# A change to a kernel

A Trainium2 kernel in raw Bass. Each change is traced through the code before it is run; then its result is given, and at the end why.

## The inputs

From the reference program:

~~~python
D_MODEL = 1024
BATCH = 1
SEQ = 256
DEPTH = 1
MEM_LEN = 256
RMS_EPS = 1e-6
SB_HEADS = 16
SB_HEAD_DIM = 64
SB_WIDTH = SB_HEADS * SB_HEAD_DIM
SB_BLOCK = 128
SSM_EXPAND = 2
SSM_INNER = SSM_EXPAND * D_MODEL
SSM_HEAD_DIM = 64
SSM_HEADS = SSM_INNER // SSM_HEAD_DIM
SSM_GROUPS = 4
SSM_STATE = 128
SSM_CONV = 4
SSM_CHUNK = 128
SSM_CONV_DIM = SSM_INNER + 2 * SSM_GROUPS * SSM_STATE
XA_HEADS = 4
XA_HEAD_DIM = D_MODEL // XA_HEADS
FFN_HIDDEN = ((8 * D_MODEL + 767) // 768) * 256
IN_SIZES = (SB_WIDTH, SB_WIDTH, SB_WIDTH, SSM_INNER, SSM_CONV_DIM, SSM_HEADS, D_MODEL, D_MODEL)
IN_WIDTH = 3 * SB_WIDTH + SSM_INNER + SSM_CONV_DIM + SSM_HEADS + 2 * D_MODEL
DEPTH_2 = 2
N_MIXERS = 3
HEAD_DIM = 64
N_MIX_HEADS = 12
MIX_WIDTH = N_MIX_HEADS * HEAD_DIM
N_MEM_HEADS = 4
MEM_WIDTH = N_MEM_HEADS * HEAD_DIM
OUT_WIDTH = MIX_WIDTH + MEM_WIDTH
Q_BLOCK = 128
MLA_Q_RANK = 256
MLA_KV_RANK = 128
MLA_NOPE_DIM = 64
MLA_ROPE_DIM = 32
MLA_V_DIM = 64
ROPE_THETA = 10000.0
def setup_inputs(seed=0):
    out = dict(first_inputs(seed))
    for name, value in second_inputs(seed + 1).items():
        if name != "x":
            out[name + "_2"] = value
    return out
def setup_inputs(seed=0):
    import zlib
    import numpy as np
    out = dict(_drawn_inputs(seed))
    spreads = {}
    factors = {'conv_b': 5.692,
     'g_ssm_norm': 3.977,
     'g_post_mix': 3.158,
     'g_pre_xa': 4.147,
     'g_mem': 2.731,
     'g_post_xa': 3.94,
     'g_pre_ffn': 3.745,
     'g_post_ffn': 5.345,
     'norm_mix_2': 3.481,
     'mem_norm_2': 8.0,
     'mem_q_gain_2': 8.0,
     'mem_k_gain_2': 8.0,
     'fox_q_gain_2': 8.0,
     'fox_k_gain_2': 8.0,
     'mla_qa_norm_2': 8.0,
     'mla_kva_norm_2': 5.242,
     'mla_q_gain_2': 8.0,
     'mla_k_gain_2': 8.0,
     'ffn_conv_b_2': 8.0}
    for name, (base, spread) in spreads.items():
        noise = np.random.default_rng([zlib.crc32(name.encode()), seed]).standard_normal(out[name].shape)
        drawn = base * np.exp(spread * noise) if base else spread * noise
        out[name] = jnp.asarray(drawn.astype(out[name].dtype))
    for name, factor in factors.items():
        out[name] = (out[name] * factor).astype(out[name].dtype)
    return out
~~~

## The kernel

This version passes the check below. Parts that the changes do not touch are left out, as marked.

~~~python
from contextlib import ExitStack
import math
import concourse.bass as bass
from concourse import mybir
F32 = mybir.dt.float32
F32R = mybir.dt.float32r
I32 = mybir.dt.int32
ALU = mybir.AluOpType
ACT = mybir.ActivationFunctionType
AX = mybir.AxisListType.X
P = 128
SEQ = 256
MT = SEQ // P
D = 1024
KD = D // P
# ... lines 16 to 19 left out
SB_HEADS, SB_DIM = 16, 64
STICK = SB_HEADS // 2
SSM_INNER, SSM_HEADS, SSM_HD, SSM_GROUPS, SSM_STATE = 2048, 32, 64, 4, 128
# ... lines 23 to 25 left out
XA_HEADS, XA_DIM = 4, 256
FFN = 2816
FT = FFN // P
C_Q, C_K, C_V, C_Z = 0, D, 2 * D, 3 * D
# ... lines 30 to 40 left out
FOX_GROUPS = [8, 0, 4]
FOX_ORDER = [6, 7, 4, 5, 0, 1, 2, 3]
Q_RANK, KV_RANK, ROPE = 256, 128, 32
QK = HD + ROPE
# ... lines 45 to 50 stand in the diff
         ("z0", ""), ("z1", ""), ("z2", ""), ("z3", ""), ("gs0", "a"), ("gs1", "a"),
         ("ssm0", "v"), ("ssm1", "v"), ("mix0", "av"), ("mix1", "av"),
         ("kx0", "av"), ("kx1", "av"), ("vx0", "av"), ("vx1", "av"), ("qx0", "av"), ("qx1", "av"),
         ("xo0", "av"), ("xo1", "av"), ("kv2", "av"),
         ("fmq", "av"), ("fvf", "av"), ("fu0", "av"), ("fu1", "av"), ("fu2", "av"), ("fv0", "av"),
# ... lines 56 to 66 left out
    def __init__(self, nc, ctx, name, known, unit=1):
        self.sem = ctx.enter_context(nc.semaphore(name))
        self.name, self.unit, self.n, self.counts = name, unit, 0, {}
        self.known = known.get(name)
    def at(self, *key):
        assert key not in self.counts, (self.name, key)
        self.n += 1
        self.counts[key] = self.n * self.unit
        return self.sem, self.unit
    def by(self, *key):
        return self.sem, self.unit if self.known is None else self.known[key]
class Kernel:
    def __init__(self, nc, ctx, ins, out, known):
        self.nc, self.ctx, self.ins, self.out = nc, ctx, ins, out
# ... lines 81 to 84 left out
    def memory(self):
        nc = self.nc
        self.top = -(-nc.sbuf_base // 64) * 64
        self.raw = self.sb("raw", [P, SLOTS, PIECE])
        self.w_hi = self.sb("w_hi", [P, SLOTS, PIECE], F32R)
        self.w_lo = self.sb("w_lo", [P, SLOTS, PIECE], F32R)
        self.X_both = self.sb("x", [P, 2, KD, SEQ], F32R)
        self.X = [self.X_both[:, part, :, :] for part in range(2)]
# ... lines 93 to 98 stand in the diff
            self.sb(name, [P, P]) for name in ("ident", "ones", "upto", "beyond", "neg_from", "neg_ones", "strict", "causal"))
        self.half_neg = self.sb("half_neg", [P, 64])
        self.cols = self.sb("cols", [P, 5 * P])
        self.small = self.sb("small", [P, 16])
# ... lines 103 to 114 left out
        self.psum_a, self.psum_b, self.psum_c = (
            self.ctx.enter_context(nc.psum_tensor(n, [P, w], F32)) for n, w in (("psum_a", 1024), ("psum_b", 1024), ("psum_c", 2048)))
# ... lines 117 to 127 left out
        at = self.top = -(-self.top // 128) * 128
        self.merged = self.put("merged", [P, KD, SEQ], at)
        self.q_t = self.put("q_t", [P, KD, SEQ], at + 8192)
        self.k_t = self.put("k_t", [P, KD, SEQ], at + 16384)
# ... lines 132 to 138 left out
        self.late = self.put("late", [P, 2, GW], self.memory_kv_at)
        self.gated = self.put("gated", [P, 2, MT, GW], at + 34048)
        self.kx = self.put("kx", [P, KD, SEQ], at)
        self.vx = self.put("vx", [P, MT, D], at + 8192)
        self.mem = self.put("mem", [P, MT, D], at + 16384)
# ... lines 144 to 146 left out
        self.qx = self.put("qx", [P, KD, SEQ], at + 16384)
# ... lines 148 to 195 left out
    def sb(self, name, shape, dt=F32):
        tensor = self.nc.alloc_sbuf_tensor_at(name, shape, dt, offset=self.top)
        self.top += -(-4 * math.prod(shape[1:]) // 32) * 32
        return tensor
    def put(self, name, shape, offset, dt=F32):
        return self.nc.alloc_sbuf_tensor_at(name, shape, dt, offset=offset)
    def weights(self):
        ins = self.ins
        win = ins["w_in"][0]
# ... lines 205 to 208 left out
        def block(key, mat, k0, nk, col, n):
            view = mat.rearrange("(k p) n -> p k n", p=P)
            piece(key, (0, nk, n, view[:, k0:k0 + nk, col:col + n]))
        def halves(unit, mat, col, n=512, k0=0, first=0):
            for h in range(2):
                block((unit, first + h), mat, k0 + 4 * h, 4, col, n)
        def square(unit, mat, col=0):
            for c in range(2):
                halves(f"{unit}{c}", mat, col + 512 * c)
        def ffn(tag, gu, dn):
# ... lines 219 to 225 left out
                gate_up(h)
                down(h - 1)
            for h in (FT - 2, FT - 1):
# ... lines 229 to 236 stand in the diff
        halves("dt", win, C_DT, SSM_HEADS)
        square("bc", win, C_XBC + SSM_INNER)
        for c in range(4):
            halves(f"xs{c}", win, C_XBC + 512 * c)
        for c in range(4):
            halves(f"z{c}", win, C_Z + 512 * c)
        square("gs", win, C_GS)
        for c in range(2):
            for h in range(2):
                halves(f"ssm{c}", ins["w_br_ssm"][0], 512 * c, k0=KD * h, first=2 * h)
# ... lines 247 to 255 stand in the diff
        block(("kv2", 0), ins["w_mem_kv_2"], 0, KD, 0, MEM_W)
        ffn("ffn", ins["w_gu"][0], ins["w_down"][0])
        fox = ins["fox_w_in_2"][0]
        block(("kv2", 1), ins["w_mem_kv_2"], 0, KD, MEM_W, MEM_W)
# ... lines 260 to 267 left out
        for layer in range(2):
# ... lines 269 to 275 left out
            for half in (1, 0):
                for c in range(2):
                    block(("out", layer, c, half), ins["w_out_2"][layer], 4 * half, 4, 512 * c, 512)
            ffn(f"ffn{layer}", ins["ffn_w_up_2"][layer], ins["ffn_w_down_2"][layer])
        self.bank = {name: (self.psum_a, self.psum_b)[j % 2] for j, (name, _) in enumerate(UNITS)}
        self.bank["z2"] = self.bank["xo0"] = self.bank["kv2"] = self.psum_a
# ... lines 282 to 289 stand in the diff
            at += n
        self.n_cols = at
        assert at <= 5 * P
    def semaphores(self, known):
        def new(name, unit=1):
# ... lines 295 to 301 left out
        self.rounded, self.split, self.used = new("rounded"), new("split"), new("used")
# ... lines 303 to 305 left out
        self.out_act, self.out_dve = new("out_act"), new("out_dve")
# ... lines 307 to 360 left out
def sync_program(k):
    sp = k.nc.sync
    for m, c in PARTS:
        sp.dma_start(k.res[:, m, part(c)], k.ins["x"][0, m * P:(m + 1) * P, part(c)]).then_inc(*k.x_in[m, c].at("x"))
    for p, (key, parts) in enumerate(k.pieces):
        s = p % SLOTS
        if p >= SLOTS:
            sp.wait_ge(*k.split.by(*k.pieces[p - SLOTS][0]))
        if p == 0:
            _, nk, n, src = parts[0]
            dst = k.raw[:, s, 0:nk * n].rearrange("p (k n) -> p k n", n=n)
            sp.dma_start(dst[:, 0:2, :], src[:, 0:2, :]).then_inc(*k.arrived_first.at())
            sp.dma_start(dst[:, 2:4, :], src[:, 2:4, :]).then_inc(*k.arrived[s].at(*key, 0))
            continue
        for off, nk, n, src in parts:
            dst = k.raw[:, s, 0:nk * n].rearrange("p (k n) -> p k n", n=n)[:, :, off:off + src.shape[2]]
            sp.dma_start(dst, src).then_inc(*k.arrived[s].at(*key, off))
def act_split(k, n=2):
    act = k.nc.scalar
    for p in range(k.act_split_at, min(k.act_split_at + n, len(k.pieces))):
        (key, parts), s = k.pieces[p], p % SLOTS
        size = parts[0][1] * parts[0][2]
        act.wait_ge(*k.arrived[s].by(*key, parts[-1][0]))
        if p >= SLOTS:
            act.wait_ge(*k.used.by(*k.pieces[p - SLOTS][0]))
        act.activation(k.w_hi[:, s, 0:size], k.raw[:, s, 0:size], ACT.Copy).then_inc(*k.rounded.at(*key))
    k.act_split_at += n
def dve_split(k, n=2):
    dve = k.nc.vector
    for p in range(k.dve_split_at, min(k.dve_split_at + n, len(k.pieces))):
        (key, parts), s = k.pieces[p], p % SLOTS
        size = parts[0][1] * parts[0][2]
        dve.wait_ge(*k.rounded.by(*key))
        dve.tensor_tensor(k.w_lo[:, s, 0:size], k.raw[:, s, 0:size], k.w_hi[:, s, 0:size].bitcast(F32),
                          ALU.subtract).then_inc(*k.split.at(*key))
    k.dve_split_at += n
def dve_split_part(k, j, of):
    dve, s = k.nc.vector, k.dve_split_at % SLOTS
    key, parts = k.pieces[k.dve_split_at]
    n = parts[0][1] * parts[0][2]
    at = slice(n * j // of, n * (j + 1) // of)
# ... lines 402 to 404 left out
    if j == of - 1:
        t.then_inc(*k.split.at(*key))
        k.dve_split_at += 1
def quarter_of(k, p, h):
    key, parts = k.pieces[p]
# ... lines 410 to 413 left out
    key, s, at = quarter_of(k, k.act_split_at, h)
# ... lines 415 to 422 left out
    key, s, at = quarter_of(k, k.dve_split_at, h)
# ... lines 424 to 432 left out
def piece_of(k, key, nk, n):
    s = k.place[key] % SLOTS
    return [w[:, s, 0:nk * n].rearrange("p (k n) -> p k n", n=n) for w in (k.w_hi, k.w_lo)]
def pe_bank(k, unit):
    pe = k.nc.tensor
    before, engines = k.before.get(unit, ("", ""))
    if "a" in engines:
        pe.wait_ge(*k.out_act.by(before))
    if "v" in engines:
        pe.wait_ge(*k.out_dve.by(before))
def pe_first(k, unit, tag):
    pe, ps = k.nc.tensor, k.bank[unit]
    for j in range(2):
        w = piece_of(k, (unit, j), 4, 512)
        for kt in range(4):
            kk = 4 * j + kt
            pe.wait_ge(*(k.split.by(unit, j) if kt == QUARTERS - 1 else k.split_part.by(unit, j, kt)))
            pe.wait_ge(*k.lo_made.by(tag, kk))
# ... lines 451 to 456 left out
def pe_turned(k, unit, act_in, pieces=(0, 1), k0=0, first=True, last=True, after=None, late=False):
    pe, ps = k.nc.tensor, k.bank[unit]
    for half, j in enumerate(pieces):
        pe.wait_ge(*k.split.by(unit, j))
        w = piece_of(k, (unit, j), 4, 512)
        for kt in range(4):
            kk = half * 4 + kt
            if after:
                pe.wait_ge(*k.lo_made.by(after, kk))
            for c in range(4):
                mm = three(k, ps[:, c * SEQ:(c + 1) * SEQ], [x[:, kt, c * P:(c + 1) * P] for x in w],
                           [x[:, k0 + kk, :] for x in act_in], first and kk == 0 and c % 2 == 0, last and kk == 7)
# ... lines 469 to 474 stand in the diff
    w = piece_of(k, key, 4, n)
    for kt in range(4):
        kk = half * 4 + kt
        if after:
            pe.wait_ge(*k.lo_made.by(after, kk))
# ... lines 480 to 483 left out
def pe_natural(k, unit, act_in, n=512, after=None):
    for half in range(2):
        pe_natural_half(k, k.bank[unit], (unit, half), act_in, n, half, after)
def act_copy_out(k, unit, dst, scale=1.0):
    act, ps = k.nc.scalar, k.bank[unit]
    act.wait_ge(*k.used.by(unit, 1))
    act.activation(dst, tiles_of(ps[:, 0:512], dst.shape[1]), ACT.Copy, scale=scale).then_inc(*k.out_act.at(unit))
def dve_copy_out(k, unit, dst, scale=1.0):
    dve, ps = k.nc.vector, k.bank[unit]
    dve.wait_ge(*k.used.by(unit, 1))
    dve.tensor_scalar(dst, tiles_of(ps[:, 512:1024], dst.shape[1]), scale, None, ALU.mult).then_inc(*k.out_dve.at(unit))
def act_norm(k, tag, src, which=0):
    at = 8 + 4 * which
    k.nc.scalar.activation(k.junk_rows[:, 0, :], src[:, 0, :], ACT.Square, accum_out=k.squares[:, at:at + 1]).then_inc(*k.norm_sq_act.at(tag))
def dve_norm_sums(k, tag, src, which=0):
    dve, at = k.nc.vector, 8 + 4 * which
# ... lines 500 to 506 left out
    pool, at = k.nc.gpsimd, 8 + 4 * which
# ... lines 508 to 510 left out
    dve, at = k.nc.vector, 8 + 4 * which
    dve.wait_ge(*k.norm_root.by(tag))
    dve.tensor_scalar(k.normed_rows[:, 1, :], src[:, 1, :], k.squares[:, at + 3:at + 4], None, ALU.mult).then_inc(*k.scaled_dve.at(tag))
def act_norm_scale(k, tag, src, which=0):
    act, at = k.nc.scalar, 8 + 4 * which
    act.wait_ge(*k.norm_root.by(tag))
    act.activation(k.normed_rows[:, 0, :], src[:, 0, :], ACT.Copy, scale=k.squares[:, at + 2:at + 3]).then_inc(*k.scaled_act.at(tag))
def quarter(k, j):
    return k.psum_c[:, 512 * (j % 4):512 * (j % 4) + SEQ]
def pe_turn(k, tag, tiles=range(KD)):
# ... lines 521 to 524 left out
    for j in tiles:
        ps = quarter(k, j)
        if j >= 4:
            pe.wait_ge(*k.lo_made.by(tag, j - 4))
# ... lines 529 to 531 left out
def pe_turn_by(k, tag, src, diagonal, kd):
    pe = k.nc.tensor
    for j in range(kd):
        ps = quarter(k, j)
        for m in range(MT):
            mm = pe.matmul(ps[:, m * P:(m + 1) * P], src[:, m, j * P:(j + 1) * P], diagonal[:, m, :], start=m == 0, stop=True,
                           skip_group_check=True)
        mm.then_inc(*k.turned.at(tag, j))
def act_turn(k, tag, dst, gain, kd=KD, k_to=0, quarters=False, split_after=None):
    act = k.nc.scalar
    for j in range(kd):
        act.wait_ge(*k.turned.by(tag, j))
        act.activation(dst[0][:, k_to + j, :], quarter(k, j), ACT.Copy,
                       scale=k.cols[:, gain + j:gain + j + 1]).then_inc(*k.hi_made.at(tag, j))
# ... lines 546 to 549 left out
def dve_turn(k, tag, dst, gain, kd=KD, k_to=0, quarters=False, splits={}):
    dve = k.nc.vector
    for j in range(kd):
# ... lines 553 to 555 left out
        dve.scalar_tensor_tensor(out=dst[1][:, k_to + j, :], in0=quarter(k, j), scalar=k.cols[:, gain + j:gain + j + 1],
                                 in1=dst[0][:, k_to + j, :].bitcast(F32), op0=ALU.mult, op1=ALU.subtract).then_inc(*k.lo_made.at(tag, j))
        if j in splits:
            dve_split_quarter(k, splits[j], True)
def part(c):
# ... lines 561 to 632 left out
        mm = pe.transpose(quarter(k, j)[:, m * P:(m + 1) * P], k.normed_rows[:, m, j * P:(j + 1) * P], k.ident[:])
# ... lines 634 to 738 left out
    act.activation(ps[1], ps[1], ACT.Square, accum_out=sums[1]).then_inc(*k.out_act.at(unit))
# ... lines 740 to 746 left out
    for unit in units:
# ... lines 748 to 762 left out
    pool, ins = k.nc.gpsimd, k.ins
# ... lines 764 to 790 left out
        for at in range(0, P, ROPE):
# ... lines 792 to 815 left out
        mm = pe.transpose(ps[:, j * P:j * P + n], k.stage[0:n, j, :], k.ident[0:n, 0:n])
# ... lines 817 to 835 left out
        mm = pe.matmul(z[:, b, SEQ:384], k.k_t[r, j, P:SEQ], k.q_t[r, j, P:SEQ], start=False, stop=False, skip_group_check=True)
# ... lines 837 to 844 left out
        mm = pe.matmul(z[:, b, SEQ:384], k.neg_from[:], L[:, SEQ:384], start=False, stop=True, skip_group_check=True)
# ... lines 846 to 868 left out
def act_stick_output(k, j):
    act = k.nc.scalar
    act.wait_ge(*k.stick_o.by(j))
    act.activation(k.Y[0][:, j, :], stick_o(k, j), ACT.Copy).then_inc(*k.stick_hi.at(j))
# ... lines 873 to 887 left out
        dve.scalar_tensor_tensor(out=d, in0=d, scalar=3.0e38, in1=strict, op0=ALU.min, op1=ALU.mult).then_inc(*k.stick_wm.at(j, b))
def dve_stick_output(k, j):
    dve = k.nc.vector
    dve.wait_ge(*k.stick_hi.by(j))
# ... lines 892 to 898 stand in the diff
    pe_stick_scores(k, 0)
    pe_stick_scores(k, 1)
    next(gates)
    next(gates)
    pe_stick_weights(k, 0)
    for j in range(1, STICK - 1):
# ... lines 905 to 908 left out
        if j == 1:
            k.nc.tensor.wait_ge(*k.out_act.by("v1"))
            k.nc.tensor.wait_ge(*k.out_dve.by("v1"))
# ... lines 912 to 922 left out
def pe_turned_tail(k):
    pe, ps = k.nc.tensor, k.bank["att0"]
    pe.wait_ge(*k.split.by("att0", 1))
    w = piece_of(k, ("att0", 1), 4, 512)
    for kt in range(4):
# ... lines 928 to 968 left out
def pe_gate_tiles(k):
    pe = k.nc.tensor
    for unit in ("ga0", "ga1"):
        if unit == "ga1":
            pe.wait_ge(*k.out_act.by("ga0"))
        for half in range(2):
            pe.wait_ge(*k.split.by(unit, half))
# ... lines 976 to 984 left out
def act_gate_out(k, c):
    act, ps = k.nc.scalar, k.bank[f"ga{c}"]
    act.wait_ge(*k.used.by(f"ga{c}", 1))
    act.activation(k.merged[:, 4 * c:4 * c + 2, :], tiles_of(ps[:, 0:512], 2), ACT.Copy)
    act.activation(k.merged[:, 4 * c + 2:4 * c + 4, :], tiles_of(ps[:, 512:1024], 2), ACT.Copy).then_inc(*k.out_act.at(f"ga{c}"))
def act_gates(k):
    act = k.nc.scalar
    act.wait_ge(*k.out_act.by("ga1"))
# ... lines 993 to 995 left out
def act_gate(k, unit, dst, c):
    act, ps = k.nc.scalar, k.bank[unit]
    act.wait_ge(*k.used.by(unit, 1))
    act.activation(dst[:, 4 * c:4 * c + 2, :], tiles_of(ps[:, 0:512], 2), ACT.Sigmoid)
    act.activation(dst[:, 4 * c + 2:4 * c + 4, :], tiles_of(ps[:, 512:1024], 2), ACT.Sigmoid).then_inc(*k.out_act.at(unit))
def dve_att(k, c):
    unit = f"att{c}"
    dve, ps = k.nc.vector, k.bank[unit]
# ... lines 1004 to 1013 left out
def pe_dt(k):
    pe, ps = k.nc.tensor, k.bank["dt"]
    for half in range(2):
        pe.wait_ge(*k.split.by("dt", half))
        hi, lo = piece_of(k, ("dt", half), 4, SSM_HEADS)
        for kt in range(4):
# ... lines 1020 to 1028 left out
        mm = pe.transpose(dt_turn_bank(k)[:, SSM_HEADS * m:SSM_HEADS * (m + 1)], dt_rows(k)[:, m * P:(m + 1) * P],
                          k.ident[0:SSM_HEADS, 0:SSM_HEADS])
# ... lines 1031 to 1041 left out
    dve, ps = k.nc.vector, k.bank["dt"]
# ... lines 1043 to 1060 left out
    at = k.col_of[name] + tap * (XBC // P) + j
    return k.cols[:, at:at + 1]
def act_conv_first(k, unit, u, tile):
    act, ps = k.nc.scalar, k.bank[unit]
    act.wait_ge(*k.used.by(unit, 1))
    for j in range(4):
        t = act.activation(k.conv[:, u, j, :], ps[:, j * SEQ:(j + 1) * SEQ], ACT.Identity,
                           scale=conv_col(k, "conv_w", 3, tile + j), bias=conv_col(k, "conv_b", 0, tile + j))
# ... lines 1069 to 1076 left out
    dve, ps = k.nc.vector, k.bank[unit]
# ... lines 1078 to 1131 left out
        unit = f"z{g}"
        ps = k.bank[unit]
# ... lines 1134 to 1149 left out
        unit = f"gs{c}"
# ... lines 1151 to 1167 left out
def pe_ssd_scores(k, g):
# ... lines 1169 to 1176 left out
    for c in range(MT):
        mm = pe.matmul(cb[:, P * c:P * c + P], k.b_t[:, g, P * c:P * c + P], k.c_t[:, g, P * c:P * c + P], start=c == 0, stop=True,
                       skip_group_check=True)
# ... lines 1180 to 1278 left out
        at = 512 * c + (4 * q + h) * SSM_HD
        mm = pe.matmul(k.psum_c[:, at:at + SSM_HD], k.rows[:, g % 2, 2 * c + q, h, :], k.xc[:, g % 2, c, 4 * q + h, :],
                       start=q == 0 and h == 0, stop=True, skip_group_check=True)
# ... lines 1282 to 1410 left out
    unit, act, u = f"z{g}", k.nc.scalar, g % 2
# ... lines 1412 to 1417 left out
    unit, dve, u = f"z{g}", k.nc.vector, g % 2
# ... lines 1419 to 1462 left out
    at = k.col_of["g_ssm_norm"] + g * 4 + j
# ... lines 1464 to 1468 left out
        (hi, _), src, gain = z_part(k, g, j)
        act.activation(hi, src, ACT.Copy, scale=gain).then_inc(*k.z_hi.at(g, j))
def dve_z_turn(k, g):
    dve = k.nc.vector
    for bank in range(2):
# ... lines 1474 to 1479 left out
    pe, unit = k.nc.tensor, f"ssm{c}"
# ... lines 1481 to 1486 left out
        for kt in range(4):
# ... lines 1488 to 1491 left out
def dve_ssm_merge(k, c):
    unit, dve = f"ssm{c}", k.nc.vector
    dve.wait_ge(*k.used.by(unit, 3))
    dve.wait_ge(*k.out_act.by(f"gs{c}"))
    for j in range(2):
        tiles = slice(4 * c + 2 * j, 4 * c + 2 * j + 2)
        g, m = k.gate_s[:, tiles, :], k.merged[:, tiles, :]
        t = dve.tensor_tensor(g, tiles_of(k.bank[unit][:, 512 * j:512 * j + 512], 2), g, ALU.mult)
        t.then_inc(*(k.out_dve.at(unit) if j else k.merge_made.at(c, 0)))
        dve.wait_ge(*(k.out_dve.by(unit) if j else k.merge_made.by(c, 0)))
        dve.tensor_tensor(g, g, m, ALU.add).then_inc(*k.merge_made.at(c, j, "sum"))
        dve.wait_ge(*k.merge_hi.by(c, j))
        dve.tensor_tensor(k.X[1][:, tiles, :], g, k.X[0][:, tiles, :].bitcast(F32), ALU.subtract).then_inc(*k.merge_lo.at(c, j))
def act_ssm_merge(k, c):
    act = k.nc.scalar
    for j in range(2):
        tiles = slice(4 * c + 2 * j, 4 * c + 2 * j + 2)
        act.wait_ge(*k.merge_made.by(c, j, "sum"))
        act.activation(k.X[0][:, tiles, :], k.gate_s[:, tiles, :], ACT.Copy).then_inc(*k.merge_hi.at(c, j))
# ... lines 1511 to 1523 left out
    for dst, turn in ((k.rotary[:, 1, :, :], 0.0), (k.rotary[:, 0, :, :], 0.25)):
# ... lines 1525 to 1528 left out
        for part in two_pi:
# ... lines 1530 to 1553 left out
    for m, (lo, hi) in enumerate(row_parts(causal)):
# ... lines 1555 to 1561 left out
    for m, (lo, hi) in enumerate(row_parts(causal)):
        act.activation(prob[:, b, lo:hi], sc[:, lo:hi], ACT.Exp, bias=peak[:, b, m:m + 1],
                       accum_out=total[:, b, m:m + 1]).then_inc(*k.exped.at(i, b, m))
def dve_normalize(k, i, b, prob, total, causal):
# ... lines 1566 to 1569 left out
    for m, (lo, hi) in enumerate(row_parts(causal)):
        dve.tensor_scalar(prob[:, b, lo:hi], prob[:, b, lo:hi], total[:, b, m:m + 1], None, ALU.mult).then_inc(*k.normed.at(i, b, m))
def pe_turn_prob(k, i, b, prob, causal):
    pe, ps = k.nc.tensor, k.psum_c[:, 512 * b:512 * b + 512]
    pe.wait_ge(*k.normed.by(i, b, 1))
    for j, at in enumerate([0, P, SEQ] if causal else [0, SEQ, P, SEQ + P]):
        mm = pe.transpose(ps[:, j * P:(j + 1) * P], prob[:, b, at:at + P], k.ident[:])
    mm.then_inc(*k.p_turned.at(i, b))
def act_turn_prob(k, i, b, prob_t, causal):
    act, n = k.nc.scalar, 384 if causal else 512
    act.wait_ge(*k.p_turned.by(i, b))
    act.activation(prob_t[:, b, 0:n], k.psum_c[:, 512 * b:512 * b + n], ACT.Copy).then_inc(*k.p_in.at(i, b))
# ... lines 1582 to 1588 left out
def turned_tiles(k, unit, act_in, half):
    pe, ps = k.nc.tensor, k.bank[unit]
    pe.wait_ge(*k.split.by(unit, half))
    w = piece_of(k, (unit, half), 4, 512)
    for kt in range(4):
        kk = 4 * half + kt
        for c in range(4):
            mm = three(k, ps[:, c * SEQ:(c + 1) * SEQ], [x[:, kt, c * P:(c + 1) * P] for x in w], [x[:, kk, :] for x in act_in],
                       kk == 0 and c % 2 == 0, kk == 7)
        if kt == 3:
            mm.then_inc(*k.used.at(unit, half))
# ... lines 1600 to 1606 stand in the diff
        tiles = range(4 * i + 2 * b, 4 * i + 2 * b + 2)
        if i:
            pe.wait_ge(*k.exped.by(("xa", i - 1), b, 1))
        for m in range(MT):
# ... lines 1611 to 1613 left out
        mm.then_inc(*k.scored.at(("xa", i), b))
def pe_cross_turn(k, i):
    for b in range(2):
        if i:
            k.nc.tensor.wait_ge(*k.p_in.by(("xa", i - 1), b))
        pe_turn_prob(k, ("xa", i), b, k.xa_p, False)
def pe_cross_weigh(k, i):
    pe, key = k.nc.tensor, ("xa", i)
    pe.wait_ge(*k.out_act.by(f"vx{i}"))
    pe.wait_ge(*k.out_dve.by(f"vx{i}"))
    for b in range(2):
        pe.wait_ge(*k.p_in.by(key, b))
        if i:
            pe.wait_ge(*k.o_lo.by(("xa", i - 1), b))
# ... lines 1628 to 1631 left out
def pe_cross(k):
    pe = k.nc.tensor
    take(turned_tiles(k, "qx1", k.X, 0), 4)
    pe_cross_scores(k, 0)
    qx1 = turned_tiles(k, "qx1", k.X, 1)
# ... lines 1637 to 1641 left out
    for b in range(2):
        pe.wait_ge(*k.o_lo.by(("xa", 0), b))
    take(natural_tiles(k, k.bank["xo0"], ("xo0", 0), k.X, 512, 0, 4, 0, KD), 4)
    pe_cross_turn(k, 1)
    for b in range(2):
        pe.wait_ge(*k.exped.by(("xa", 1), b, 1))
# ... lines 1648 to 1651 left out
    for b in range(2):
        pe.wait_ge(*k.o_lo.by(("xa", 1), b))
# ... lines 1654 to 1657 left out
    kt = 4 * i + 2 * b
# ... lines 1659 to 1662 left out
        key = ("xa", i)
# ... lines 1664 to 1677 left out
    act, key = k.nc.scalar, ("xa", i)
    for b in range(2):
        (hi, _), o = cross_out(k, i, b)
# ... lines 1681 to 1684 left out
        key = ("xa", i)
# ... lines 1686 to 1695 left out
def dve_cross_out(k, i):
    dve, key = k.nc.vector, ("xa", i)
    for b in range(2):
        (hi, lo), o = cross_out(k, i, b)
        dve.wait_ge(*k.o_hi.by(key, b))
        dve.tensor_tensor(lo, o, hi.bitcast(F32), ALU.subtract).then_inc(*k.o_lo.at(key, b))
def ffn_ps(k, h):
    return (k.psum_a, k.psum_b)[h % 2]
def pe_gate_up_first(k, ps, w, after):
    pe = k.nc.tensor
    pe.wait_ge(*k.hi_made.by(after, 0))
    for j in range(2):
        hi, lo = (x[:, 0, j * P:(j + 1) * P] for x in w)
# ... lines 1709 to 1711 left out
    for j in range(2):
        pe.matmul(ps[:, 512 * j + SEQ:512 * j + 512], w[0][:, 0, j * P:(j + 1) * P], k.X[1][:, 0, :], start=False, stop=False,
                  skip_group_check=True)
    pe_turn_late(k, after, 0)
def pe_gate_up(k, tag, h, after=None):
    pe, ps, key = k.nc.tensor, ffn_ps(k, h), (tag, "gu", h)
# ... lines 1718 to 1723 left out
    for kt in range(1 if after else 0, KD):
        if after:
            pe.wait_ge(*k.lo_made.by(after, kt))
        hi, lo = ([x[:, kt, j * P:(j + 1) * P] for j in range(2)] for x in w)
# ... lines 1728 to 1736 left out
    pe, u, key = k.nc.tensor, h % 2, (tag, "dn", h)
# ... lines 1738 to 1749 left out
    pe, u, key = k.nc.tensor, h % 2, (tag, "dn", h)
# ... lines 1751 to 1756 left out
        mm = three(k, k.psum_c[:, D * m + 512 * n:D * m + 512 * n + 512], [x[:, u, m * P:(m + 1) * P] for x in k.hid],
                   [x[:, 512 * n:512 * n + 512] for x in w], False, True)
# ... lines 1759 to 1763 left out
    ps, at = ((b, 0), (b, 512), (c, 0), (c, D), (c, 512), (c, D + 512))[j % 6]
# ... lines 1765 to 1836 left out
    at = k.col_of[name] + (layer * 6 + tap * 2 + j if name == "ffn_conv_w_2" else layer * 2 + j) * FT + h
# ... lines 1838 to 1852 left out
def dve_hidden(k, tag, h, layer):
    dve, u, ps = k.nc.vector, h % 2, ffn_ps(k, h)
    halves = h != FT - 3
# ... lines 1856 to 1954 left out
        key = ("out", layer, c, 0)
        mm = three(k, (k.psum_a, k.psum_b)[c][:, 512 * m:512 * m + 512], [y[:, kt, m * P:(m + 1) * P] for y in k.Y],
                   [x[:, kt, :] for x in piece_of(k, key, 4, 512)], False, True)
# ... lines 1958 to 2007 left out
def act_fox_rows(k, unit, m):
    act, ps = k.nc.scalar, k.bank[unit]
    dst, n, _ = fox_rows(k, unit)
# ... lines 2011 to 2017 left out
def dve_fox_rows(k, unit):
    dve, ps = k.nc.vector, k.bank[unit]
    dst, n, _ = fox_rows(k, unit)
# ... lines 2021 to 2032 left out
def pool_fox_rows(k, unit):
    pool = k.nc.gpsimd
    dst, n, at = fox_rows(k, unit)
# ... lines 2036 to 2147 left out
def pe_fox_scores(k, n):
# ... lines 2149 to 2153 left out
    for m, (lo, hi) in enumerate(x.parts):
        for b in range(2):
            r = slice(64 * b, 64 * b + 64)
            mm = pe.matmul(x.score[b][:, lo:hi], x.queries[r, P * m:P * m + P], x.keys[r, 0:hi - lo], start=m == 0, stop=x.memory,
                           skip_group_check=True)
# ... lines 2159 to 2167 left out
    for b in range(2):
        pe.matmul(diagonal_of(x.score[b]), k.ident_r[:], k.causal_r[:].unsqueeze(1).to_broadcast([P, 2, P]), start=False, stop=True,
                  skip_group_check=True).then_inc(*k.scored.at(x.key, b))
# ... lines 2171 to 2249 left out
def natural_tiles(k, ps, key, act_in, n, k0, nk, first, count, rounds=False, after=None, part_of=None, quarters=False, by_rows=False):
# ... lines 2251 to 2255 left out
    for kt in range(nk):
# ... lines 2257 to 2260 left out
        if after:
# ... lines 2262 to 2267 left out
            for m in range(MT):
                mm = pe.matmul(ps[:, m * 512:m * 512 + n], act_in[1][:, kk, m * P:(m + 1) * P], w[0][:, kt, :], start=False, stop=kk == last,
                               skip_group_check=True)
# ... lines 2271 to 2702 left out
def pe_lat_rope(k, g):
# ... lines 2704 to 2706 left out
    before = ("mla", 2 * g + 1)
# ... lines 2708 to 2749 left out
def pe_lat_scores(k, n):
# ... lines 2751 to 2757 left out
    for m, (lo, hi) in enumerate(x.parts):
        for b in range(2):
            r = slice(64 * b, 64 * b + 64)
            mm = pe.matmul(x.score[b][:, lo:hi], x.queries[r, P * m:P * m + P], x.keys[r, 0:hi - lo], start=m == 0, stop=x.memory,
                           skip_group_check=True)
# ... lines 2763 to 2766 left out
    for m, (lo, hi) in enumerate(x.parts):
        for b in range(2):
            r = slice(64 * b + 32 * x.j, 64 * b + 32 * x.j + 32)
            pe.matmul(x.score[b][:, lo:hi], x.rope[0][r, P * m:P * m + P], x.rope[1][r, 0:hi - lo], start=False, stop=False,
                      skip_group_check=True)
    for b in range(2):
        pe.matmul(diagonal_of(x.score[b]), k.ident_r[:], k.causal_r[:].unsqueeze(1).to_broadcast([P, 2, P]), start=False, stop=True,
                  skip_group_check=True).then_inc(*k.scored.at(x.key, b))
# ... lines 2775 to 3043 left out
def tensor_program(k):
# ... lines 3045 to 3052 left out
    pe_warm(k, A, 7)
    pe.wait_ge(*k.scaled_dve.by("mix", 1))
    pe_turn_rows(k, "mix", 1)
# ... lines 3056 to 3064 stand in the diff
    pe_columns(k, "rest", column_tiles(k), k.psum_c)
    pe_bank(k, "v1")
    pe_natural(k, "v1", k.X)
# ... lines 3068 to 3091 left out
    for half in range(2):
        pe.wait_ge(*k.merge_lo.by(half, 1))
        for unit in ("mix0", "mix1"):
            if half == 0:
# ... lines 3096 to 3104 stand in the diff
        tiles = natural_tiles(k, k.bank["vx0"], ("vx0", half), k.Y, 512, 4 * half, 4, 0, KD)
        for j in range(4):
            take(tiles, 1)
            if half == 0 and j < 2:
                pe_turn(k, "xa", range(4 + 2 * j, 6 + 2 * j))
        for _ in tiles:
# ... lines 3111 to 3118 stand in the diff
        pe.wait_ge(*k.post_gain_dve.by("xo", m, 0))
    take(natural_tiles(k, k.bank["kv2"], ("kv2", 0), k.Y, MEM_W, 0, KD, 0, KD, after="mem2"), KD)
    pe_turn_parts(k, "pre_ffn")
    pe.wait_ge(*k.out_act.by("kv2", 0))
    pe.wait_ge(*k.out_dve.by("kv2", 0))
# ... lines 3124 to 3135 left out
def scalar_program(k):
    act, col = k.nc.scalar, k.col_of
    sq = k.squares
    load_rows(k, act, k.first_rows, *NAMES[0])
    act_first_squares(k)
    act_split_quarter(k, 0)
    act.wait_ge(*k.x_in[1, 1].by("x"))
# ... lines 3143 to 3152 stand in the diff
            act.preload_act_table_set("natural_log_exp_and_others")
        act_copy_out(k, f"v{c}", k.v_n[:, 0:1, 512 * c:512 * c + 512])
    act.wait_ge(*k.cols_in.by("rest"))
    act.wait_ge(*k.consts_in.by("positions", MT - 1))
# ... lines 3157 to 3190 left out
    act.wait_ge(*k.mem_in.by("mem"))
# ... lines 3192 to 3199 left out
    act.wait_ge(*k.used.by("mix1", 1))
    act_post(k, "mix1", [k.bank["mix1"][:, 0:512], k.bank["mix1"][:, 512:1024]], [k.og[:, 0, 512:1024], k.og[:, 1, 512:1024]],
             [sq[:, 5:6], sq[:, 7:8]])
    act_split(k)
    act_copy_out(k, "kx0", k.kx[:, 0:2, :])
    act.wait_ge(*k.res_added.by("mix", 0))
# ... lines 3206 to 3212 stand in the diff
    act_split(k)
# ... lines 3214 to 3220 stand in the diff
    act_split(k, 1)
    act_norm_scale(k, "mem2", k.mem, 1)
    act_split(k, 1)
    act_turn(k, "mem2", k.Y, col["mem_norm_2"])
# ... lines 3225 to 3250 left out
    for m, c in PARTS:
        act.wait_ge(*k.res_added.by("ffn1", m, c))
        act.dma_start(k.out[0, m * P:(m + 1) * P, part(c)], k.res[:, m, part(c)]).then_inc(*k.stored.at(m, c))
    act.wait_ge(*k.stored.by(MT - 1, 1))
def vector_program(k):
    dve, col = k.nc.vector, k.col_of
    dve_columns(k, "first", [(0, 8)], k.psum_b)
# ... lines 3258 to 3267 stand in the diff
    dve.wait_ge(*k.cols_in.by("rest"))
    dve.wait_ge(*k.consts_in.by("positions", MT - 1))
    dve.wait_ge(*k.masks.by("freq", 15))
# ... lines 3271 to 3309 left out
    dve.wait_ge(*k.mem_in.by("mem"))
# ... lines 3311 to 3317 left out
    dve.wait_ge(*k.used.by("mix1", 1))
    dve_post(k, "mix1", [k.bank["mix1"][:, 0:512], k.bank["mix1"][:, 512:1024]], [k.og[:, 0, 512:1024], k.og[:, 1, 512:1024]], k.gain[:, 512:1024])
    dve_split(k)
    dve_copy_out(k, "kx0", k.kx[:, 2:4, :])
    dve_add_normed(k, "mix", ("mix0", "mix1"), k.og, 2)
    dve.wait_ge(*k.res_added.by("mix", 1))
# ... lines 3324 to 3330 stand in the diff
    dve_split(k)
# ... lines 3332 to 3338 stand in the diff
    dve_split(k, 1)
    dve_norm_scale(k, "mem2", k.mem, 1)
    dve_split(k, 1)
    dve_turn(k, "mem2", k.Y, col["mem_norm_2"])
# ... lines 3343 to 3368 left out
def gpsimd_program(k):
# ... lines 3370 to 3373 left out
    pool.dma_start(k.mem[:, :, :], ins["mem"][0].rearrange("(m p) d -> p m d", p=P)).then_inc(*k.mem_in.at("mem"))
# ... lines 3375 to 3378 left out
    pool.wait_ge(*k.scored.by(("xa", 1), 1))
    pool.dma_start(k.mem[:, :, :], ins["mem_2"][0].rearrange("(m p) d -> p m d", p=P)).then_inc(*k.mem_in.at("mem_2"))
# ... lines 3381 to 3397 left out
def kernel(**inputs):
# ... lines 3399 to 3401 left out
    def build(strides):
        nc = _bacc.Bacc("TRN2", target_bir_lowering=False, num_devices=1)
        arrays, ins = {}, {}
        for name, value in inputs.items():
# ... lines 3406 to 3409 left out
            ins[name] = nc.dram_tensor(f"in_{name}_dram", a.shape, mybir.dt.from_np(a.dtype), kind="ExternalInput").ap()
# ... lines 3411 to 3417 left out
~~~

## The check

Each version is built for the chip and then run in the instruction-level simulator with its race detector on. The run must end, and the outputs must be finite and agree with the reference within bounds. A version can fail by a data race, a semaphore race, a deadlock, NaN or inf, wrong values, a read of memory that it has not written, or a refusal by the build. The simulator fills memory that was never written with NaN and refuses most reads of bytes that still belong to an earlier tile.

## Change 1, to the kernel above

~~~diff
--- before.py
+++ after.py
@@ -45,6 +45,8 @@
 MLA_IN = Q_RANK + KV_RANK + ROPE + MEM_W
 PAIRS = HEADS // 2 + MEM_HEADS // 2
 UP = 8 * QK + 8 * HD
+WIDE = [(unit, c) for unit in ("q1", "k0", "k1") for c in range(2)]
+WIDE_CROSS = [(unit, c) for unit in ("kx1", "qx0") for c in range(2)]
 UNITS = [("q0", "av"), ("q1", "av"), ("k0", "av"), ("k1", "av"), ("v0", "av"), ("v1", "av"),
          ("att0", "v"), ("att1", "v"),
          ("dt", "v"), ("bc0", "v"), ("bc1", "v"), ("xs0", "v"), ("xs1", "v"), ("xs2", "v"), ("xs3", "v"),
@@ -93,6 +95,7 @@
         x_lo_at = self.top - 4 * KD * SEQ
         y_hi_at = self.top
         self.Y = [self.sb(n, [P, 2 * KD, SEQ], F32R) for n in ("y_hi", "y_lo")]
+        self.Y_both = self.put("y_both", [P, 2, 2 * KD, SEQ], y_hi_at, F32R)
         y_lo_at = self.top - 8 * KD * SEQ
         self.res = self.sb("res", [P, MT, D])
         self.ident, self.ones, self.upto, self.beyond, self.neg_from, self.neg_ones, self.strict, self.causal = (
@@ -229,8 +232,10 @@
                 gate_up(h)
             for h in range(FT - 3, FT):
                 down(h)
-        square("q", win, C_Q)
-        square("k", win, C_K)
+        halves("q0", win, C_Q)
+        for unit, col in (("q1", C_Q + 512), ("k0", C_K), ("k1", C_K + 512)):
+            for c in range(2):
+                block((unit, c), win, 0, KD, col + SEQ * c, SEQ)
         square("v", win, C_V)
         square("ga", win, C_GA)
         square("att", ins["w_br_att"][0])
@@ -247,9 +252,13 @@
         for h in range(2):
             for c in range(2):
                 block((f"mix{c}", h), ins["w_mix_out"][0], 4 * h, 4, 512 * c, 512)
-        square("kx", ins["w_xkv"][0])
+        halves("kx0", ins["w_xkv"][0], 0)
+        for c in range(2):
+            block(("kx1", c), ins["w_xkv"][0], 0, KD, 512 + SEQ * c, SEQ)
         square("vx", ins["w_xkv"][0], D)
-        square("qx", ins["w_xq"][0])
+        for c in range(2):
+            block(("qx0", c), ins["w_xq"][0], 0, KD, SEQ * c, SEQ)
+        halves("qx1", ins["w_xq"][0], 512)
         for h in range(2):
             for c in range(2):
                 block((f"xo{c}", h), ins["w_xo"][0], 4 * h, 4, 512 * c, 512)
@@ -282,8 +291,19 @@
         self.bank["xo1"] = self.bank["kv2_values"] = self.psum_b
         self.bank["ga0"] = self.bank["ga1"] = self.psum_c[:, 1024:2048]
         self.bank["mla0"], self.bank["mla1"] = self.psum_a, self.psum_b
+        for key, ps in zip(WIDE, (self.psum_b, self.psum_c[:, 0:1024], self.psum_a, self.psum_b, self.psum_c[:, 0:1024],
+                                  self.psum_c[:, 1024:2048])):
+            self.bank[key] = ps
+        for key, ps in (("vx0", self.psum_a), ("vx1", self.psum_b), *zip(WIDE_CROSS, (self.psum_a, self.psum_b) * 2)):
+            self.bank[key] = ps
         self.before = {name: UNITS[j - 2] for j, (name, _) in enumerate(UNITS) if j >= 2}
         del self.before["fmq"], self.before["fvf"]
+        self.before[WIDE[2]] = ("q0", "av")
+        for key, before in ((WIDE[3], WIDE[0]), (WIDE[4], WIDE[1]), ("v0", WIDE[2]), ("v1", WIDE[3])):
+            self.before[key] = (before, "v")
+        (k0, k1), (q0, q1) = WIDE_CROSS[:2], WIDE_CROSS[2:]
+        self.before.update({k0: ("mix1", "av"), k1: ("kx0", "av"), "vx0": (k0, "v"), "vx1": (k1, "v"), q0: ("vx0", "av"), q1: ("vx1", "av"),
+                            "qx1": (q0, "v")})
         self.col_of, at = {}, 0
         for name, n in NAMES:
             self.col_of[name] = at
@@ -469,6 +489,38 @@
             if late and kk < 2:
                 pe_turn(k, after, range(4 + 2 * kk, 6 + 2 * kk))
         mm.then_inc(*k.used.at(unit, j))
+def pe_wide(k, key, act_in):
+    pe, ps = k.nc.tensor, k.bank[key]
+    pe.wait_ge(*k.split.by(*key))
+    hi, lo = piece_of(k, key, KD, SEQ)
+    for kt in range(KD):
+        for j in range(2):
+            pe.matmul(ps[:, 512 * j:512 * j + 512].rearrange("p (n t) -> p n t", n=2), hi[:, kt, j * P:(j + 1) * P], act_in[:, :, kt, :],
+                      start=kt == 0, stop=False, skip_group_check=True)
+        for j in range(2):
+            mm = pe.matmul(ps[:, 512 * j:512 * j + SEQ], lo[:, kt, j * P:(j + 1) * P], act_in[:, 0, kt, :], start=False, stop=kt == KD - 1,
+                           skip_group_check=True)
+    mm.then_inc(*k.used.at(*key))
+def wide_sums(k, key):
+    return [k.bank[key][:, 0:1024].rearrange("p (j n t) -> p j n t", j=2, n=2)[:, :, part, :] for part in range(2)]
+def act_wide_out(k, key, dst, scale):
+    act = k.nc.scalar
+    act.wait_ge(*k.used.by(*key))
+    act.activation(dst, wide_sums(k, key)[1], ACT.Copy, scale=scale).then_inc(*k.out_act.at(key))
+def dve_wide_out(k, key, dst, scale):
+    dve = k.nc.vector
+    dve.wait_ge(*k.out_act.by(key))
+    dve.scalar_tensor_tensor(out=dst, in0=wide_sums(k, key)[0], scalar=scale, in1=dst, op0=ALU.mult,
+                             op1=ALU.add).then_inc(*k.out_dve.at(key))
+def wide_dst(k, key):
+    unit, c = key
+    if key in WIDE_CROSS:
+        dst, scale = (k.kx, 1.0) if unit == "kx1" else (k.qx, XA_DIM ** -0.5)
+        at = 4 * int(unit[2]) + 2 * c
+        return dst[:, at:at + 2, :], scale
+    tiles, scale = (k.q_t, SB_DIM ** -0.5) if unit[0] == "q" else (k.k_t, 1.0)
+    at = 4 * int(unit[1]) + 2 * c
+    return tiles[:, at:at + 2, :], scale
 def pe_natural_half(k, ps, key, act_in, n, half, after=None):
     pe = k.nc.tensor
     pe.wait_ge(*k.split.by(*key))
@@ -892,7 +944,7 @@
     dve.tensor_tensor(k.Y[1][:, j, :], stick_o(k, j), k.Y[0][:, j, :].bitcast(F32), ALU.subtract).then_inc(*k.stick_lo.at(j))
 def pe_stick(k):
     k.nc.tensor.wait_ge(*k.cols_in.by("rest"))
-    for unit in ("q0", "q1", "k0", "k1", "v0"):
+    for unit in ("q0", WIDE[-1], "v0"):
         k.nc.tensor.wait_ge(*k.out_act.by(unit))
         k.nc.tensor.wait_ge(*k.out_dve.by(unit))
     gates = pe_gate_tiles(k)
@@ -1600,7 +1652,7 @@
         yield
 def pe_cross_scores(k, i):
     pe = k.nc.tensor
-    for unit in (f"qx{i}", f"kx{i}"):
+    for unit in ("qx1", WIDE_CROSS[1]) if i else (WIDE_CROSS[3], "kx0"):
         pe.wait_ge(*k.out_act.by(unit))
         pe.wait_ge(*k.out_dve.by(unit))
     for b in range(2):
@@ -3056,9 +3108,9 @@
     pe_warm(k, A, 2)
     pe_bank(k, "q0")
     pe_first(k, "q0", "mix")
-    for unit in ("q1", "k0", "k1"):
-        pe_bank(k, unit)
-        pe_turned(k, unit, k.X)
+    for key in WIDE:
+        pe_bank(k, key)
+        pe_wide(k, key, k.X_both)
     pe_bank(k, "v0")
     pe_natural(k, "v0", k.X)
     pe.wait_ge(*k.rows_in.by("mla_kva_norm_2", 4))
@@ -3096,9 +3148,11 @@
                 pe_bank(k, unit)
             pe_natural_half(k, k.bank[unit], (unit, half), k.X, 512, half)
     pe_turn(k, "mem", range(4))
-    for unit in ("kx0", "kx1"):
-        pe_bank(k, unit)
-        pe_turned(k, unit, k.Y, after="mem" if unit == "kx0" else None, late=unit == "kx0")
+    pe_bank(k, "kx0")
+    pe_turned(k, "kx0", k.Y, after="mem", late=True)
+    for key in WIDE_CROSS[:2]:
+        pe_bank(k, key)
+        pe_wide(k, key, k.Y_both)
     pe_turn(k, "xa", range(4))
     pe_bank(k, "vx0")
     for half in range(2):
@@ -3111,8 +3165,10 @@
             pass
     pe_bank(k, "vx1")
     pe_natural(k, "vx1", k.Y)
-    pe_bank(k, "qx0")
-    pe_turned(k, "qx0", k.X, after="xa")
+    pe.wait_ge(*k.lo_made.by("xa", KD - 1))
+    for key in WIDE_CROSS[2:]:
+        pe_bank(k, key)
+        pe_wide(k, key, k.X_both)
     pe_bank(k, "qx1")
     pe_cross(k)
     for m in range(MT):
@@ -3143,10 +3199,11 @@
     act_first_scale(k)
     act.wait_ge(*k.cols_in.by("first"))
     act_turn(k, "mix", k.X, col["g_pre_mix"], quarters=True)
-    for name, dst, scale in (("q", k.q_t, SB_DIM ** -0.5), ("k", k.k_t, 1.0)):
-        for c in range(2):
-            act_split(k)
-            act_copy_out(k, f"{name}{c}", dst[:, 4 * c:4 * c + 2, :], scale)
+    act_split(k)
+    act_copy_out(k, "q0", k.q_t[:, 0:2, :], SB_DIM ** -0.5)
+    for key in WIDE:
+        act_split(k, 1)
+        act_wide_out(k, key, *wide_dst(k, key))
     for c in range(2):
         act_split(k)
         if c:
@@ -3206,7 +3263,8 @@
     act_norm(k, "xa", k.res)
     act_split(k)
     act_norm_scale(k, "xa", k.res)
-    act_copy_out(k, "kx1", k.kx[:, 4:6, :])
+    for key in WIDE_CROSS[:2]:
+        act_wide_out(k, key, *wide_dst(k, key))
     act_turn(k, "xa", k.X, col["g_pre_xa"])
     act_split(k)
     act_copy_out(k, "vx0", k.vx[:, 0:1, 0:512])
@@ -3214,7 +3272,8 @@
     act_copy_out(k, "vx1", k.vx[:, 0:1, 512:1024])
     act_rotary(k)
     act_split(k)
-    act_copy_out(k, "qx0", k.qx[:, 0:2, :], XA_DIM ** -0.5)
+    for key in WIDE_CROSS[2:]:
+        act_wide_out(k, key, *wide_dst(k, key))
     act_cross(k)
     act.wait_ge(*k.mem_in.by("mem_2"))
     act_norm(k, "mem2", k.mem, 1)
@@ -3258,10 +3317,11 @@
     dve_first_norm(k)
     dve.wait_ge(*k.cols_in.by("first"))
     dve_turn(k, "mix", k.X, col["g_pre_mix"], quarters=True)
-    for name, dst, scale in (("q", k.q_t, SB_DIM ** -0.5), ("k", k.k_t, 1.0)):
-        for c in range(2):
-            dve_split(k)
-            dve_copy_out(k, f"{name}{c}", dst[:, 4 * c + 2:4 * c + 4, :], scale)
+    dve_split(k)
+    dve_copy_out(k, "q0", k.q_t[:, 2:4, :], SB_DIM ** -0.5)
+    for key in WIDE:
+        dve_split(k, 1)
+        dve_wide_out(k, key, *wide_dst(k, key))
     dve_split(k)
     dve_copy_out(k, "v0", k.v_n[:, 1:2, 0:512])
     dve_columns(k, "rest", column_tiles(k), k.psum_c)
@@ -3324,7 +3384,8 @@
     dve_norm_sums(k, "xa", k.res)
     dve_split(k)
     dve_norm_scale(k, "xa", k.res)
-    dve_copy_out(k, "kx1", k.kx[:, 6:8, :])
+    for key in WIDE_CROSS[:2]:
+        dve_wide_out(k, key, *wide_dst(k, key))
     dve_turn(k, "xa", k.X, col["g_pre_xa"])
     dve_split(k)
     dve_copy_out(k, "vx0", k.vx[:, 1:2, 0:512])
@@ -3332,7 +3393,8 @@
     dve_rotary(k)
     dve_copy_out(k, "vx1", k.vx[:, 1:2, 512:1024])
     dve_split(k)
-    dve_copy_out(k, "qx0", k.qx[:, 2:4, :], XA_DIM ** -0.5)
+    for key in WIDE_CROSS[2:]:
+        dve_wide_out(k, key, *wide_dst(k, key))
     dve_cross(k)
     dve.wait_ge(*k.mem_in.by("mem_2"))
     dve_norm_sums(k, "mem2", k.mem, 1)
~~~

### Trace

1. Hunks in order.
 - Constants: `WIDE` holds six keys for q1, k0, k1. `WIDE_CROSS` holds four for kx1, qx0.
 - `memory`: `Y_both` aliases `y_hi`/`y_lo`.
 - `weights`: pieces for those units become 8 x 256 blocks.
 - Banks and `before`: entries for the ten keys, and for v0, v1, vx0, vx1, qx1.
 - New functions: `pe_wide`, `wide_sums`, `act_wide_out`, `dve_wide_out`, `wide_dst`.
 - `pe_stick` and `pe_cross_scores`: waits renamed.
 - PE, ACT and DVE programs: calls replaced, and split steps of one piece in the first part.

2. `Y_both`. `y_hi` is [P, 16, 256] F32R, 16384 bytes per partition, and `sb` pads to 32, so `y_lo` starts at `y_hi_at + 16384`. `Y_both[:, 1, 0, 0]` is element 16*256 = 4096, or 16384 bytes. The view matches, and `X_both` is the tensor that `k.X` slices. The `Y` bytes are written under their own names with dtype F32R, before the `lo_made("mem", kk)` waits of kx0. kx0 runs before kx1 and waits for all eight kk. No unwritten byte is read.

3. Pieces. `block((unit, c), win, 0, KD, col + SEQ * c, SEQ)` has 8*256 = 2048 elements, as many as 4*512. Each unit still has two pieces in the same place, so slot numbers are unchanged. Columns: ("q1",1) takes C_Q+512+256, which is tiles 6 and 7; `wide_dst` gives 4*1+2*1 = 6. ("kx1",0) gives 4, and ("qx0",1) gives 2 with columns 256 to 511. All agree.

4. `pe_wide` arithmetic. At kt=0, j=0, `start=True` writes 512 columns of one bank: columns 0-255 get hi*x_hi and columns 256-511 get hi*x_lo. Bank j=1 does the same. Then lo*x_hi adds to columns 0-255 with start=False. The Trainium skill's PSUM page says that a matmul without `first_mm` adds where the bit is set, and the preceding write set it. At kt=3 everything adds; at kt=7 `used` rises on the last matmul, and the skill says matmuls finish in program order. The two parts sum to the three products. Output is 512 fp32, exactly one bank, and the moving operand is 512 wide, the limit. Columns 256-511 never see stop=True; the printed fox scores likewise end off-diagonal columns without it when `x.memory` is false, and `last_mm` has no effect by the skill.

5. Evacuation. ACT writes `dst = scale * part1`, raising `out_act.at(key)`. DVE waits for `out_act.by(key)`, then writes `part0*scale + dst`. One PSUM input and one SBUF input is legal. Keys are passed unstarred in `at`, in `by`, and in `pe_bank`'s `by(before)`, so the stored key is `(("q1",0),)` everywhere. Both engines never read a bank together, because DVE starts after ACT ends.

6. First banks: (q1,0) B, (q1,1) C low, (k0,0) A, (k0,1) B, (k1,0) C low, (k1,1) C high, v0 A, v1 B. (q1,1) and (k1,1) have no `before`. C was last the `quarter` banks of the mix turn, and `pe_first` waits for `lo_made("mix", 0..7)`, which DVE raises after reading both the quarter and ACT's `hi`. (q1,0) on B follows `dve_columns` "first", which stands ahead of those `lo_made` increments on DVE. The others: (k0,0) after q0 "av"; (k0,1) after (q1,0); (k1,0) after (q1,1); v0 after (k0,0); v1 after (k0,1). Each pairs the right bank, and "v" suffices because DVE follows ACT.

7. Question: `pe_columns(k, "rest", ..., k.psum_c)` follows v0; does PE know that k1 has left C? DVE order with q0 split in quarters: split q1,0 and q1,1; out q0; split k0,0; out q1,0; split k0,1; out q1,1; split k1,0; out k0,0; split k1,1; out k0,1; split v0,0; out k1,0; split v0,1; out k1,1. `pe_natural` of v0 waits for split (v0,1), which comes after out (k1,0), so C low is free. Out (k1,1) is not covered, but it is C high, columns 1024-2047. `assert at <= 5 * P` bounds the columns at 640. The body of `pe_columns` is left out; packed columns stay in banks 0 and 1. No conflict is shown.

8. Later C users: `pe_stick` waits for `WIDE[-1]` = (k1,1) on `out_act` and `out_dve`. Each semaphore is raised by one engine in order, so all earlier keys are covered. Gate tiles in C high come after that.

9. Deadlock, first part: before out of WIDE[i], ACT and DVE have split pieces up to 4+i. Piece 4+i needs `used` of piece 4+i-SLOTS; with several slots that is a unit PE finishes without that out. PE at WIDE[3] needs out of WIDE[0], placed after split of piece 4 only. Trip 4 behaves alike, and trip 5 has no `before`. No cycle.

10. Cross banks by UNITS parity: mix0 B, mix1 A, kx0 B. New: (kx1,0) A after mix1; (kx1,1) B after kx0; vx0 A after (kx1,0); vx1 B after (kx1,1); (qx0,0) A after vx0 "av"; (qx0,1) B after vx1 "av"; qx1 A after (qx0,0). All correct. The xa turns stay in C, which the wide units no longer touch here.

11. Cross waits. `after="xa"` was dropped from qx0, but `pe.wait_ge(*k.lo_made.by("xa", KD - 1))` stands before both wide units; that semaphore is raised in order by DVE. `pe_cross_scores(0)` waits for (qx0,1) and kx0: it reads tiles 0-3 of both. Trip 1 waits for qx1 and (kx1,1): tiles 4-7. ACT copies vx1 before the split preceding qx0, so PE's wait at (qx0,1) is met. `xo0` still has `before` naming "qx0", a key no longer raised; printed `pe_cross` starts xo0 through `natural_tiles` without `pe_bank`, though some of its lines are left out.

12. Wider ACT writes. ACT now writes kx tiles 6-7 and qx tiles 2-3, formerly DVE's. kx overlays `merged`, whose last DVE read precedes `merge_lo`, on which PE waits before mix. qx tiles 0-3 overlay row tile 0 of `mem`, already scaled and turned before kx0. `mem_2` loads after `scored(("xa",1),1)`, when qx is consumed.

13. Weighing. The riskiest new access is the "rest" columns entering C after k1; the split of (v0,1) behind out (k1,0) closes banks 0-1, and the column bound keeps clear of C high. The left-out lines leave some doubt, but the printed ones lead to correct sums and orders. A pass is the forecast.

Verdict before the run: it passes the check (chance of passing: 85 in 100).

### Result

The version read memory that it had not written, or went out of bounds.

~~~text
RuntimeError: Attempt to read data for sbuf tensor y_both_55 (id: 12) accessed memory that's potentially conflicting with
  - y_hi_53 (line 200, 
~~~

## Trying a fix

Step 2 of the trace judged this alias sound because its addresses match. The message, cut after its first entry, says otherwise: `y_both_55`, made by `put`, is read where `y_hi_53`, made by `sb` at line 200, owns the bytes. Ownership follows the tensor, not the address. The reader is `pe_wide(k, key, k.Y_both)` for kx1; `act_turn` and `dve_turn` wrote those bytes through `k.Y`, hence under `y_hi` and `y_lo`. The added `self.put("y_both", ...)` line set it off. A repair has to give writers and the wide reader one tensor. `X_both` already does so: one allocation, with `self.X` as two slices, so it has no such slip. Doing the same for `Y` keeps the 512-column operand; reading `y_hi` and `y_lo` separately would give up the wide matmul.

~~~diff
--- before.py
+++ after.py
@@ -95,6 +95,6 @@
         x_lo_at = self.top - 4 * KD * SEQ
         y_hi_at = self.top
-        self.Y = [self.sb(n, [P, 2 * KD, SEQ], F32R) for n in ("y_hi", "y_lo")]
-        self.Y_both = self.put("y_both", [P, 2, 2 * KD, SEQ], y_hi_at, F32R)
+        self.Y_both = self.sb("y_both", [P, 2, 2 * KD, SEQ], F32R)
+        self.Y = [self.Y_both[:, part, :, :] for part in range(2)]
         y_lo_at = self.top - 8 * KD * SEQ
         self.res = self.sb("res", [P, MT, D])
~~~

Both halves now belong to `y_both`, so the kx1 matmuls read the tensor that was written. The space is unchanged: 2 * 16 * 256 * 4 = 32768 bytes, as two blocks of 16384, so `y_hi_at`, `y_lo_at` and `res` keep their addresses. Left-out uses of `k.Y` now meet a view instead of a tensor, which likely serves, as it does for `k.X`. Overlays between the halves, or a later hidden fault in the qx0 and vx banks, remain the risk. A pass is likelier. Chance of passing: 82 in 100.

The patched version passed the check.

The run confirms that one owner for both halves of `Y` ends the refusal; the patched version was not run on a chip. The patch quiets the check while the program reads the same bytes at the same addresses. It adds no order, gives up no part of the change, and no other place to mend shows. That the kx1 matmul was the refused read, and that `act_turn` and `dve_turn` wrote its bytes, is likely: the message names no instruction, and the "mem" turn calls are left out.

## Why change 1 failed

The deciding rule comes from the check's text: most reads of bytes still held by an earlier tile are refused, even if they were written. No printed line writes through `Y_both`, so its first read could not pass. Before the change, the kx1 matmuls read their operand through `k.Y`, the tensors under whose names the `Y` bytes are written.

On a chip the alias would read the same bytes, already waited for by the `lo_made` waits of kx0; by the code only the checker objects (not run).

The trace in hindsight. Step 2 went wrong. Its address sum is right, but it noted that "The `Y` bytes are written under their own names" and closed with "No unwritten byte is read", without asking which tensor owns them.

The step even named the safe pattern, `X_both`, "the tensor that `k.X` slices", without seeing the difference; the patched version follows it. An overlay of step 12, `kx` on `merged`, is written under the new name before it is read: `act_copy_out(k, "kx0", k.kx[:, 0:2, :])`.

Step 7 also took `assert at <= 5 * P` as a bound on PSUM; by the printed lines it bounds the columns of the SBUF tensor `cols`, and the body of `pe_columns`, which would carry it to PSUM, is left out. That did not decide the result.

Step 12 has `mem` "turned before kx0". Only tiles 0 to 3 are: kx0 is called with `late=True`, and `pe_turned` turns tiles 4 to 7 inside it. The overlay does not suffer, because the scaling reads `mem` and the turn reads `normed_rows`.

To carry over. When a change adds a second allocation over live buffers, check that the bytes are written under the new name before the first read of it; equal addresses and proper waits do not satisfy this checker, while slices of one tensor do.
